# A change to a kernel

A Trainium2 kernel in Tile. Each change is traced through the code before it is run; then its result is given, and at the end why.

## The inputs

From the reference program:

~~~python
D_MODEL = 1024
BATCH = 1
SEQ = 256
DEPTH = 2
DEC_BATCH = 1
DEC_SEQ = 512
PAST_LEN = 128
N_META = 16
BLOCK = 128
WINDOW = 128
ROPE_THETA = 500000.0
MLA_HEADS = D_MODEL // 64
MLA_NOPE = 64
MLA_ROPE = 32
MLA_V = 64
MLA_KV_RANK = 4 * MLA_NOPE
MLA_Q_RANK = 3 * MLA_KV_RANK
GQA_Q_HEADS = 16
GQA_KV_HEADS = 4
GQA_GROUP = GQA_Q_HEADS // GQA_KV_HEADS
GQA_HEAD_DIM = D_MODEL // GQA_Q_HEADS
GQA_ROT = GQA_HEAD_DIM // 4
D_FF = 4 * D_MODEL
N_MLA_LAYERS = (DEPTH + 1) // 2
N_GQA_LAYERS = DEPTH // 2
DN_ALPHA = (2.0 * DEPTH) ** 0.25
DN_BETA = (8.0 * DEPTH) ** -0.25
LN_EPS = 1e-5
RMS_EPS = 1e-6
NEG_INF = -1e30
kernel_name = 'hybrid_mla_swa_sink_encoder'
_drawn_inputs = setup_inputs
def setup_inputs(seed: int = 0) -> dict:
    key = jax.random.key(seed)
    ks = jax.random.split(key, 20)
    def nrm(k, shape, scale):
        return jax.random.normal(k, shape, jnp.float32) * scale
    d = D_MODEL
    a, g = N_MLA_LAYERS, N_GQA_LAYERS
    qkv_out = (GQA_Q_HEADS + 2 * GQA_KV_HEADS) * GQA_HEAD_DIM
    return {
        'x_prompt': nrm(ks[0], (BATCH, SEQ, d), 1.0),
        'x_sample': nrm(ks[1], (DEC_BATCH, DEC_SEQ, d), 1.0),
        'meta_tokens': nrm(ks[2], (N_META, d), 1.0),
        'mla_w_in': nrm(ks[3], (a, d, MLA_Q_RANK + MLA_KV_RANK + MLA_ROPE), d ** -0.5),
        'mla_g_q': 1.0 + nrm(ks[4], (a, MLA_Q_RANK), 0.02),
        'mla_w_uq': nrm(ks[5], (a, MLA_Q_RANK, MLA_HEADS * (MLA_NOPE + MLA_ROPE)), MLA_Q_RANK ** -0.5),
        'mla_g_kv': 1.0 + nrm(ks[6], (a, MLA_KV_RANK), 0.02),
        'mla_w_ukv': nrm(ks[7], (a, MLA_KV_RANK, MLA_HEADS * (MLA_NOPE + MLA_V)), MLA_KV_RANK ** -0.5),
        'mla_w_o': nrm(ks[8], (a, MLA_HEADS * MLA_V, d), DN_BETA * (MLA_HEADS * MLA_V) ** -0.5),
        'gqa_w_qkv': nrm(ks[9], (g, d, qkv_out), d ** -0.5),
        'gqa_sink': nrm(ks[10], (g, GQA_Q_HEADS), 0.5),
        'gqa_w_o': nrm(ks[11], (g, GQA_Q_HEADS * GQA_HEAD_DIM, d), DN_BETA * (GQA_Q_HEADS * GQA_HEAD_DIM) ** -0.5),
        'mlp_w1': nrm(ks[12], (DEPTH, d, D_FF), d ** -0.5),
        'mlp_w2': nrm(ks[13], (DEPTH, D_FF, d), DN_BETA * D_FF ** -0.5),
        'ln1_g': 1.0 + nrm(ks[14], (DEPTH, d), 0.02),
        'ln1_b': nrm(ks[15], (DEPTH, d), 0.02),
        'ln2_g': 1.0 + nrm(ks[16], (DEPTH, d), 0.02),
        'ln2_b': nrm(ks[17], (DEPTH, d), 0.02),
    }
def setup_inputs(seed=0):
    import zlib
    import numpy as np
    out = dict(_drawn_inputs(seed))
    spreads = {}
    factors = {'meta_tokens': 3.944, 'mla_g_q': 8.0, 'mla_g_kv': 8.0, 'gqa_sink': 22.857}
    for name, (base, spread) in spreads.items():
        noise = np.random.default_rng([zlib.crc32(name.encode()), seed]).standard_normal(out[name].shape)
        drawn = base * np.exp(spread * noise) if base else spread * noise
        out[name] = __import__('jax').numpy.asarray(drawn.astype(out[name].dtype))
    for name, factor in factors.items():
        out[name] = (out[name] * factor).astype(out[name].dtype)
    return out
~~~

## The kernel

This version passes the check below. Parts that the changes do not touch are left out, as marked.

~~~python
import math
from contextlib import ExitStack
from types import SimpleNamespace
import numpy as np
import concourse.bass as bass
import concourse.tile as tile
from concourse import mybir
from concourse._compat import with_exitstack
from concourse.masks import make_identity
F32 = mybir.dt.float32
F32R = mybir.dt.float32r
AF = mybir.ActivationFunctionType
# ... lines 13 to 15 left out
P = 128
D = 1024
NT = 800
META = 16
HALF = 400
# ... lines 21 to 62 left out
        self.tag, self.make, self.t, self.left, self.fresh, self.after = tag, make, t, 0, True, ()
# ... lines 64 to 76 left out
        h.after = set()
# ... lines 78 to 83 left out
    def task(self, engine, cost, run, reads=(), writes=(), new=(), port=False, ends=(), other=None):
        n, deps, held = len(self.tasks), set(), {}
        for x in (*reads, *writes):
            while isinstance(x, tuple):
                x = x[0]
            if isinstance(x, Held):
                held[id(x)] = x
        for h in new:
            self.turns[h.tag].append(h)
        for x in reads:
            w, r = self.last.setdefault(x, [[], []])
            deps.update(w)
            r.append(n)
        for x in writes:
            w, r = self.last.setdefault(x, [[], []])
            deps.update(r or w)
            self.last[x] = [[n], []]
        for h in held.values():
            h.left += 1
            deps.update(h.after)
        for h in ends:
            h.after.add(n)
        self.tasks.append((engine, cost, run, deps - {n}, list(held.values()), port or engine == "POOL"))
        self.ways.append([(engine, cost, run)] + ([other] if other else []))
# ... lines 108 to 119 left out
        at = {id(h): h.t for v in self.given.values() for h in v}
# ... lines 121 to 182 left out
        after = [[] for _ in range(n)]
# ... lines 184 to 223 left out
        self.begin, self.at, self.took = best[1:]
# ... lines 225 to 247 left out
class Weights:
# ... lines 249 to 254 left out
    def load(self, parts=1):
        nc = self.nc
        i = self.next
        key, src, n, where = self.specs[i]
# ... lines 259 to 294 left out
def tile_encoder(ctx: ExitStack, tc: tile.TileContext, ins: dict, y):
    nc = tc.nc
    V, S, G = nc.vector, nc.scalar, nc.gpsimd
# ... lines 298 to 340 left out
    def use(key, src, n=1024, where=None):
# ... lines 342 to 349 left out
    def mm3(out, lh, ll, rh, rl, start, stop, **kw):
        nc.tensor.matmul(out, lh, rh, start=start, stop=False, **kw)
        nc.tensor.matmul(out, lh, rl, start=False, stop=False, **kw)
        nc.tensor.matmul(out, ll, rh, start=False, stop=stop, **kw)
# ... lines 354 to 369 left out
        S.activation(out, out, AF.Sqrt, bias=eps, scale=D / count)
# ... lines 371 to 393 left out
    with ExitStack() as st:
# ... lines 395 to 451 left out
        def pair_weights(o):
# ... lines 453 to 459 left out
            def parts_to(dst, src):
                hi, lo = [dst[:, i].rearrange("p (k m) -> p k m", m=P) for i in range(2)]
# ... lines 462 to 515 left out
        def pair(o, u, w22, steps):
# ... lines 517 to 521 left out
            X, Y, Z = [ps_w(f"in{n}{o}")[:, :HALF] for n in "xyz"]
# ... lines 523 to 581 left out
    DVE, ACT, POOL = lambda n: 150 + 1.05 * n, lambda n: 170 + 0.835 * n, lambda n: 185 + 1.67 * n
    MM = {400: 183, 384: 174, 272: 126, 264: 122, 256: 119}
    def both(*names):
        return [(x, y) for x in names for y in ("hi", "lo")]
# ... lines 586 to 590 left out
        def split_to(out, view, name, reads, n, ends=()):
# ... lines 592 to 596 left out
        def weights(src, nm, tag="wsp", make=None):
# ... lines 598 to 607 left out
        def layer_norm(nm, hf, z, n, gi, bi, ss, out, name, tag, st=(), ends=()):
# ... lines 609 to 628 left out
                def run():
                    for i in range(n // g):
                        nc.tensor.matmul(sb.t[:g, i : i + 1], v.t[:, i * g : (i + 1) * g], ones, start=True, stop=True)
# ... lines 632 to 636 left out
                def run():
                    for i in range(n // g):
                        nc.tensor.matmul(rb.t[:, i * g : (i + 1) * g], rst[:g, i : i + 1].to_broadcast([g, P]), ident[:g, :g], start=True, stop=True)
# ... lines 640 to 665 left out
    Q, K = [
# ... lines 667 to 693 left out
    def attention0():
        plan = Plan(
            {"wsp": NWSP, "wraw": WRAW, "w": 4, "s": 2, "qy": 2, "qsh": 2, "v0": 2, "v1": 2, "nm": 6, "rs": 6, "p": PROBS, "pt": 2, "ptm": 2, "sqa": 6, "xr": 3},
            {
                "wsp": lambda k: WSP[k],
                "w": lambda k: ps_w(f"wa_{k}"),
                "s": lambda k: ps_s(f"sa_{k}"),
# ... lines 701 to 703 left out
        plan.busy = {"DVE": 1500.0, "ACT": 1500.0, "POOL": 6000.0}
        t = steps(plan)
        new, split_to, layer_norm = t.new, t.split_to, t.layer_norm
        st1 = plan.stage("output", open_output)
        st2 = plan.stage("hidden", open_hidden)
# ... lines 709 to 714 left out
        def project(w, nk, width, off, act, cols, n, name, ends=()):
# ... lines 716 to 771 left out
            def run():
                for b in (b0, b0 + 1):
                    o = (b - b0) * 256
                    for k in range(2):
                        a = c0 + META + b * P
                        r = [w.t[:, i, 512 + k * 256 : 768 + k * 256] for i in range(2)]
                        mm3(ps.t[:, o : o + 256], ckv[0][:, k, a : a + P], ckv[1][:, k, a : a + P], r[0], r[1], k == 0, k == 1)
# ... lines 779 to 785 left out
            def run():
                for k in range(2):
                    r = [w.t[:, i, 512 + k * 256 : 768 + k * 256] for i in range(2)]
                    mm3(ps.t[:META, :256], ckv[0][:, k, :META], ckv[1][:, k, :META], r[0], r[1], k == 0, k == 1)
# ... lines 790 to 795 left out
            def run():
                for i, (q0, qm) in enumerate(cols):
                    nc.tensor.matmul(st.t[:qm, i : i + 1], ssq[:, q0 : q0 + qm], ones, start=True, stop=True)
# ... lines 799 to 823 left out
        def soft(s, p, u, j, c, es, no):
# ... lines 825 to 830 left out
            nm, rs = (new(x, lambda x=x: ap.tile([106, 2], F32, tag=x, name=f"{x}{nm_}", bufs=6)) for x in ("nm", "rs"))
# ... lines 832 to 835 left out
            def scores():
                i = 0
                for e in es:
                    rows = slice(0, 96) if e == 0 else slice(0, P)
# ... lines 840 to 857 left out
            else:
                plan.task("DVE", DVE(544), lambda: V.tensor_reduce(nm.t[:qm], ps.t[:qm, :2, :T], axis=AX.X, op=ALU.max, negate=True), reads=[ps], writes=[nm], new=[nm])
                plan.task("DVE", 210, lambda: V.tensor_scalar(nm.t[:qm], nm.t[:qm], sc, None, ALU.mult), reads=[nm, "rq"], writes=[nm])
                for e in range(2):
                    plan.task(
                        "ACT", 660,
                        lambda e=e: S.activation(pt.t[:qm, e, :T], ps.t[:qm, e, :T], AF.Exp, bias=nm.t[:qm, e : e + 1], scale=sc, accum_out=rs.t[:qm, e : e + 1]),
                        reads=[ps, nm, "exp"], writes=[(pt, e), (rs, e)], new=[pt, rs] if e == 0 else [],
                    )
                plan.task("DVE", 165, lambda: V.reciprocal(rs.t[:qm], rs.t[:qm]), reads=[(rs, 0), (rs, 1)], writes=[rs])
            for x, e in enumerate(es):
# ... lines 869 to 874 left out
                w = T - META
                if (s, e) in SCALE_DVE:
                    on, cost = "DVE", 220 + 0.52 * w
                    f = lambda row=row, r=r: V.tensor_scalar(row()[:, META:T], row()[:, META:T], r(), None, ALU.mult)
                else:
                    on, cost = "POOL", POOL(w)
                    f = lambda row=row, r=r, w=w: G.tensor_tensor(row()[:, META:T], row()[:, META:T], r().to_broadcast([qm, w]), ALU.mult)
                plan.task(on, cost, f, reads=[rs], writes=[(pt, x)], port=True)
            return pt
        def unit(s, p, u, no):
# ... lines 885 to 892 left out
            parts = [(j, c, es) for j, c in enumerate(UNITS[s][u]) for es in groups]
# ... lines 894 to 896 left out
            def turn(i):
# ... lines 898 to 901 left out
                def run():
                    if s == 1:
                        src = [pt.t[:qm].rearrange("p a b -> p (a b)")[:, META + k * P : META + (k + 1) * P] for k in range(4)]
                    else:
                        src = [pt.t[:qm, x, META + k * P : META + (k + 1) * P] for x in range(2) for k in range(2)]
                    for k in range(4):
                        nc.tensor.transpose(ps.t[:, k * qm : (k + 1) * qm], src[k], ident[:qm, :qm])
                plan.task("PE", 4 * 0.9 * qm, run, reads=[(pt, x) for x in range(len(es))], writes=[ps], new=[ps])
                def copy():
                    x = ps.t[:, : 4 * qm]
                    if s == 1:
                        return S.copy(PT.t[:, es[0], :, cols], x.rearrange("p (k q) -> p k q", q=qm))
                    return S.copy(PT.t[:, :, :2, cols], x.rearrange("p (e k q) -> p e k q", q=qm, e=2))
                plan.task("ACT", ACT(4 * qm), copy, reads=[ps], writes=[(PT, j, e) for e in es], new=[PT] if i == 0 else [])
            def tmeta():
                ps = new("w")
                def run():
                    for e in range(2):
                        nc.tensor.transpose(ps.t[:, e * qx : (e + 1) * qx], pk[e][:qx], ident[:qx, :qx])
                plan.task("PE", 200, run, reads=[("pk", no % 3, e, j) for e in range(2) for j in range(3)], writes=[ps], new=[ps])
                plan.task(
                    "ACT", ACT(2 * qx), lambda: S.copy(PTm.t[:, :, :qx], ps.t[:, : 2 * qx].rearrange("p (e q) -> p e q", q=qx)),
                    reads=[ps], writes=[PTm], new=[PTm],
                )
            def avs():
                vt, vm, ps = V_[s, g], vmz[g % 2], new("w")
                h0 = 128 * r
                def run():
                    av = ps.t
                    for k in range(nb):
                        for e in range(2):
                            nc.tensor.matmul(
                                av[64 * e : 64 * e + 64, :n],
                                vt.t[:, k, h0 + 64 * e : h0 + 64 * e + 64],
                                PT.t[:, e, k, :n],
                                start=k == 0, stop=False, skip_group_check=True,
                            )
                    for j, (qa, qm) in enumerate(ch):
                        for e in range(2):
                            nc.tensor.matmul(
                                av[64 * e : 64 * e + 64, qa - q0 : qa - q0 + qm],
                                vm[:, j, h0 + 64 * e : h0 + 64 * e + 64],
                                PTm.t[:, e, :qm],
                                start=False, stop=j == nq - 1, skip_group_check=True,
                            )
                reads = [*[(PT, j, e) for j in range(nq) for e in range(2)], PTm, *[(vt, b) for b in range(0, nb, 2)], *[("vm", g % 2, c) for c in range(3)]]
                plan.task("PE", nb * 1.69 * n + nq * 175 + 200, run, reads=reads, writes=[ps], new=[ps], ends=[st2])
                if s == 0:
                    cuts = [(0, 272, 0, 0)]
                elif u == 0:
                    cuts = [(0, META, 1, 128), (META, 144, 0, 272), (144, 272, 1, 0), (272, 318, 1, 144)]
                else:
                    cuts = [(318, 528, 1, 190)]
                for a, b, hf, d in cuts:
                    plan.task(
                        "ACT", ACT(b - a), lambda a=a, b=b, hf=hf, d=d: S.copy(acc[:, hf, p, d : d + b - a], ps.t[:, a - q0 : b - q0]),
# ... lines 958 to 964 left out
        def osplit(hf, k):
            split_to(
                lambda: (a0["O"][0][:, hf, k], a0["O"][1][:, hf, k]), lambda: acc[:, hf, k], ("o", hf, k), [st1, *pieces_of[hf, k]], HALF,
            )
        def residual(hf, o):
# ... lines 970 to 983 left out
            stages = [] if hf == 0 and o < 4 else [st2]
            plan.task(
                "SP", 1500, lambda: nc.sync.dma_start(view(), ins["xT1"][o, :, hf * HALF : (hf + 1) * HALF]),
                reads=stages, writes=[part_], new=[x] if fresh else [], ends=[] if stages else [st2],
# ... lines 988 to 990 left out
        def out_steps(hf, o):
# ... lines 992 to 996 left out
            def step(ks):
                def run():
                    O = a0["O"]
                    for k in ks:
                        a = k * P
                        mm3(view(), w.t[:, 0, a : a + P], w.t[:, 1, a : a + P], O[0][:, hf, k], O[1][:, hf, k], k == 0, k == 7)
                plan.task("PE", 3 * len(ks) * MM[HALF], run, reads=[w, *both(w, *[("o", hf, k) for k in ks])], writes=[ps], new=[ps] if ks[0] == 0 else [])
                if ks[-1] < 7:
                    return
                plan.task(
                    "DVE", DVE(HALF), lambda: V.scalar_tensor_tensor(z[:, o], x(), ALPHA, view(), ALU.mult, ALU.add),
                    reads=[ps, part_], writes=[("acc", hf, o)], ends=[] if stages else [st2],
                )
                if o:
                    on, e, cost = ("POOL", G, POOL(HALF)) if o < POOL_SUMS else ("DVE", V, DVE(HALF))
                    s = lambda: a0["late" if hf else "ss"]
                    plan.task(
                        on, cost, lambda: e.tensor_tensor(s(), z[:, 0] if o == 1 else s(), z[:, o], ALU.add),
                        reads=[("acc", hf, o), *([("acc", hf, 0)] if o == 1 else []), st2 if hf else st1], writes=[("ss", hf)], port=True,
# ... lines 1016 to 1030 left out
        for p in range(8):
            for s in (0, 1):
# ... lines 1033 to 1039 left out
                seq = [(f, tr, i == len(x[0]) - 1, x[2]) for x in units for i, (f, tr) in enumerate(zip(x[0], x[1]))]
# ... lines 1041 to 1056 left out
                for i, (f, tr, is_last, lt) in enumerate(seq):
# ... lines 1058 to 1091 left out
        mean, sums, scale = layer_norm("a0", 0, acc[:, 0], HALF, 0, 1, lambda: a0["ss"], lambda o: (a0["h"][0][:, 0, o], a0["h"][1][:, 0, o]), "h", "sqa", [st2])
# ... lines 1093 to 1110 left out
    def h2_tile(mp, nm, n):
        return mp.tile([P, 2, n], F32R, tag="h2", name=f"h2_{nm}", bufs=14)
    def mlp_middle(mp, sqp, late_sum, T, n, l, tiles, yt=None, txs=None, ends=None):
        plan = Plan(
            {"wsp": NWSP, "wraw": WRAW, "wx": 1, "w22": 1, "h2": 14, "sq": 6, "w": 8, "fo": 2, "fs": 1},
            {
                "h2": lambda k: h2_tile(mp, f"{l}_{k}", n),
                "sq": lambda k: sq_tile(sqp, f"{l}_{k}"),
                "wsp": spare([x for _, x in W.ready.values()]),
# ... lines 1120 to 1125 left out
        ENGINE = {"DVE": V, "POOL": G}
        plan.busy = {"DVE": 1300.0, "ACT": 300.0, "POOL": 300.0}
        st = plan.stage("end", lambda: open_end())
        c0 = (0, 0) if l == 0 else (META, 0)
        def new(tag, make=None):
            return plan.held(tag, make)
        def weights(nm):
            return new("wsp")
        def either(w, f, **kw):
            plan.task("POOL", POOL(w), lambda: f(G), other=("DVE", DVE(w), lambda: f(V)), **kw)
        def raw(src, nm, tag="wraw"):
            w = src.shape[-1]
            if tag == "wraw":
                r = new(tag, lambda: wp.tile([P, 1024], F32, tag="wraw", name=f"wraw{nm}", bufs=WRAW))
            else:
                r = new(tag, lambda: mp.tile([P, 1024], F32, tag=tag, name=f"{tag}{nm}", bufs=1))
            plan.task("SP", 3.6 * w, lambda: nc.sync.dma_start(r.t[:, :w], src), writes=[(r, 0), (r, 1)], new=[r])
            return r
        def bank(nm):
            return new("w")
        def tmp(nm):
# ... lines 1147 to 1150 left out
            def run():
                o, x, y = get()
                ENGINE[engine].tensor_tensor(o, x, y, op)
            plan.task(engine, cost, run, reads=[*a, *b], writes=out)
        def split_weights(dst, dc, src, sc):
            w = dc.stop - dc.start
            plan.task(
                "ACT", 210 + 0.82 * w, lambda: S.copy(dst.t[:, 0, dc], src.t[:, sc]),
                reads=parts(src, sc), writes=[(p, "hi") for p in parts(dst, dc)], new=[dst] if dst.fresh else [],
            )
            dst.fresh = False
            plan.task(
                "DVE", 160 + 1.04 * w,
                lambda: V.tensor_tensor(dst.t[:, 1, dc], src.t[:, sc], dst.t.bitcast(F32)[:, 0, dc], ALU.subtract),
                reads=[*parts(src, sc), *[(p, "hi") for p in parts(dst, dc)], dst], writes=[(p, "lo") for p in parts(dst, dc)], port=True,
            )
        def wparts(h, c):
            return [h, *[(p, x) for p in parts(h, c) for x in ("hi", "lo")]]
# ... lines 1169 to 1173 left out
        lo, hi = slice(0, 512), slice(512, 1024)
        def up_weights(j):
# ... lines 1176 to 1179 left out
            split_weights(ua, lo, a, lo)
            weight_add((a, lo), (a, lo), (b, lo), ALU.subtract, 512)
            weight_add((b, lo), (b, lo), (b, hi), ALU.add, 512)
            split_weights(ua, hi, b, lo)
            weight_add((b, lo), (b, hi), (a, lo), ALU.subtract, 512)
            split_weights(ub, lo, b, lo)
            weight_add((b, lo), (a, hi), (b, lo), ALU.subtract, 512)
            split_weights(ub, hi, b, lo)
            split_weights(uc, lo, a, lo)
            split_weights(uc, hi, a, hi)
            split_weights(w22, lo, b, hi)
            return ua, ub, uc, w22
        def split_hidden(c):
            d = new("h2")
            plan.task("ACT", 530, lambda: S.copy(d.t[:, 0], c.t[:, :n]), reads=[c], writes=[(d, "hi")], new=[d])
            plan.task(
                "DVE", 570, lambda: V.tensor_tensor(d.t[:, 1], c.t[:, :n], d.t.bitcast(F32)[:, 0], ALU.subtract),
                reads=[c, (d, "hi")], writes=[(d, "lo")], port=True,
# ... lines 1198 to 1217 left out
        def layer_norm():
            z = acc[:, 1]
            gi, bi = (0, 1) if l == 0 else (4, 5)
            pieces = [(0, HALF, 0)] if l == 0 else [(0, P, 0), (P + META, HALF, P)]
# ... lines 1222 to 1225 left out
            def mean():
                plan.task("PE", 690, lambda: nc.tensor.matmul(pm.t[:, :HALF], part, total.t, start=True, stop=True), reads=[total], writes=[pm], new=[pm])
                for o in range(8):
# ... lines 1229 to 1231 left out
                    if o > 1:
                        v = vs[o % 2]
                        on, cost = ("POOL", 852) if o in POOL_SQUARES else ("DVE", 570)
# ... lines 1235 to 1239 left out
                def run():
                    for i in range(4):
                        nc.tensor.matmul(st.t[:100, i : i + 1], v.t[:, i * 100 : (i + 1) * 100], ones, start=True, stop=True)
# ... lines 1243 to 1245 left out
            def scale():
                def run():
                    for i in range(4):
                        nc.tensor.matmul(rb.t[:, i * 100 : (i + 1) * 100], rst[:100, i : i + 1].to_broadcast([100, P]), ident[:100, :100], start=True, stop=True)
                plan.task("PE", 760, run, reads=["rst"], writes=[rb], new=[rb])
                for o in range(8):
                    key = ("acc", 1, o)
                    plan.task("DVE", 570, lambda o=o: V.tensor_tensor(z[:, o], z[:, o], rb.t[:, :HALF], ALU.mult), reads=[rb, key], writes=[key])
                    for a, b, d in pieces:
                        plan.task(
                            "ACT", 185 + 0.82 * (b - a),
                            lambda o=o, a=a, b=b, d=d: S.activation(z[:, o, d : d + b - a], z[:, o, a:b], AF.Identity, bias=gb[:, bi, o : o + 1], scale=gb[:, gi, o : o + 1]),
# ... lines 1258 to 1261 left out
        def split_in(X, at, src, name, reads):
            hi, lo = [x[at] for x in X]
            view = src if callable(src) else lambda: src
            plan.task("ACT", 530, lambda: S.copy(hi, view()), reads=reads, writes=[(name, "hi")])
            plan.task("DVE", 570, lambda: V.tensor_tensor(lo, view(), hi.bitcast(F32), ALU.subtract), reads=[*reads, (name, "hi")], writes=[(name, "lo")], port=True)
# ... lines 1267 to 1281 left out
        def acts(name, i, ks):
            return [((name, i, k), x) for k in ks for x in ("hi", "lo")]
        def up_slab(j, hf, w, steps=(range(8),), between=None):
            ps, d = bank(f"uf{l}_{j}{hf}"), tmp(f"f{l}_{j}{hf}")
            for i, ks in enumerate(steps):
                def run(ks=ks):
                    for k in ks:
                        a = k * P
                        mm3(ps.t[:, :n], w.t[:, 0, a : a + P], w.t[:, 1, a : a + P], h[0][:, hf, k, :n], h[1][:, hf, k, :n], k == 0, k == 7)
# ... lines 1291 to 1296 left out
        def residual():
            tr = {}
            def transposes(hf, q):
# ... lines 1300 to 1302 left out
                    def run(ps=ps, a=a):
                        for o in range(4):
                            nc.tensor.transpose(ps.t[:, o * P : (o + 1) * P], acc[:, hf, 4 * q + o, a : a + P], ident)
                    plan.task("PE", 460, run, reads=[("acc", hf, 4 * q + o) for o in range(4)], writes=[ps], new=[ps])
                for i, (t, x) in enumerate([(0, 0), (1, 0)] if q == 0 else [(2, 0), (0, 1), (1, 1), (2, 1)]):
# ... lines 1308 to 1316 left out
        def up_pair(j, operands, beside=None, over=()):
# ... lines 1318 to 1320 left out
            def product(ps, w, c, X, k0, start, stop, fresh):
                x = X[0]
                def run():
                    for k in range(4):
                        a = c.start + k * P
                        mm3(
                            ps.t[:, :n], w.t[:, 0, a : a + P], w.t[:, 1, a : a + P], x[0][:, k0 + k, :n], x[1][:, k0 + k, :n],
                            start and k == 0, stop and k == 3, skip_group_check=True,
                        )
                reads = [*wparts(w, c), *acts(X[1], X[2], range(k0, k0 + 4))]
                plan.task("PE", 12 * MM, run, reads=reads, writes=[ps], new=[ps] if fresh else [], ends=over)
            def copy(d, ps, f=AF.Copy):
                plan.task("ACT", 500, (lambda: S.copy(d.t[:, :n], ps.t[:, :n])) if f is AF.Copy else (lambda: S.activation(d.t[:, :n], ps.t[:, :n], f)), reads=[ps], writes=[d], new=[d])
# ... lines 1334 to 1345 left out
            X, Y, Z = bank(f"ux{l}_{j}"), bank(f"uy{l}_{j}"), bank(f"uz{l}_{j}")
# ... lines 1347 to 1353 left out
            product(X, ua, lo, B[1], 0, True, False, True)
            copy(a, X)
            product(Y, ua, hi, Ts[0], 0, True, False, True)
            copy(e, Y)
            product(X, ub, lo, Ts[1], 0, False, False, False)
            copy(b, X)
            product(Y, ub, hi, B[0], 4, False, True, False)
# ... lines 1361 to 1364 left out
            product(X, uc, lo, Ts[2], 0, False, False, False)
# ... lines 1366 to 1371 left out
            product(Z, uc, hi, B[1], 4, True, True, True)
# ... lines 1373 to 1380 left out
            product(X, w22, lo, B[0], 0, False, True, False)
            copy(r, X, AF.Relu)
# ... lines 1383 to 1387 left out
        def down_weights(g, npair):
            w = 512 * npair
            c = slice(0, w)
            src = ins[f"w2b_{l}"][g]
            A11, A21, A22 = (raw(src[x, :, :w], f"{l}d{g}{x}") for x in range(3))
# ... lines 1393 to 1401 left out
            A12 = raw(src[3, :, :w], f"{l}d{g}3", "wx" if l else "wraw")
# ... lines 1403 to 1420 left out
        def down_group(g, ops, pairs):
            W7 = {}
            X, Y, Z = ([bank(f"{x}{l}_{g}{q}") for q in range(NQ)] for x in "xyz")
            def part(x, banks, start, stop, r, hf, ps):
                w = W7[x]
                for q in range(NQ):
                    def run(q=q):
                        for p in ps:
                            op, s, e = ops[p], start and p == 0, stop and p == len(ops) - 1
                            if l == 0:
                                a = p * 512 + q * P
                                mm3(banks[q].t[:, :n], w.t[:, 0, a : a + P], w.t[:, 1, a : a + P], op[x].t[:, 0], op[x].t[:, 1], s, e, skip_group_check=True)
                            else:
                                a = slice(p * 512, (p + 1) * 512)
                                t = slice(q * P, (q + 1) * P)
                                mm3(banks[q].t, op[x].t[:, 0, t], op[x].t[:, 1, t], w.t[:, 0, a], w.t[:, 1, a], s, e, skip_group_check=True)
                    reads = [*wparts(w, slice(512 * ps[0], 512 * (ps[-1] + 1))), *[(ops[p][x], y) for p in ps for y in ("hi", "lo")]]
# ... lines 1438 to 1460 left out
        def down_first():
# ... lines 1462 to 1466 left out
            def reads(w, hf):
                return [*wparts(w, c), *[(F[k, hf], x) for k in range(4) for x in ("hi", "lo")]]
            if l == 0:
                for i in range(4):
                    w = tile(i)
                    for hf, oo in [(hf, oo) for hf in range(2) for oo in range(2)]:
                        ps, o = bank(f"da{i}{oo}{hf}"), 2 * i + oo
                        def run(w=w, ps=ps, hf=hf, oo=oo):
                            for k in range(4):
                                x, a = F[k, hf].t, k * 256 + oo * P
                                mm3(ps.t[:, :n], w.t[:, 0, a : a + P], w.t[:, 1, a : a + P], x[:, 0], x[:, 1], k == 0, k == 3)
# ... lines 1478 to 1480 left out
            for r in range(2):
                ws = [tile(2 * r + i) for i in range(2)]
                banks = {}
                for i, t in [(i, t) for t in range(6) for i in range(2)] if r == 0 else [(i, t) for a in (0, 3) for i in range(2) for t in range(a, a + 3)]:
# ... lines 1485 to 1491 left out
                    def run(w=ws[i], ps=banks[t], i=i, t=t):
                        tok = slice(t % 3 * P, (t % 3 + 1) * P)
                        for k in range(2):
                            x, a = F[2 * i + k, t // 3].t, slice(k * 512, k * 512 + 512)
                            mm3(ps.t, x[:, 0, tok], x[:, 1, tok], w.t[:, 0, a], w.t[:, 1, a], i == k == 0, i == k == 1, skip_group_check=True)
# ... lines 1497 to 1519 left out
        for g, js in enumerate(GROUPS):
# ... lines 1521 to 1527 left out
        def end(t):
# ... lines 1529 to 1537 left out
            def piece(i):
                c, ps = pieces[i], bank(f"e{t}{i}")
                r, w = c.start // 512, c.stop - c.start
                def run():
                    for k in range(4):
                        wk, a, x = last[2 * r + k // 2].t, k % 2 * 512 + c.start - 512 * r, tiles[LAST + k][hf].t
                        mm3(ps.t[:, :w], x[:, 0, tok], x[:, 1, tok], wk[:, 0, a : a + w], wk[:, 1, a : a + w], k == 0, k == 3)
                reads = [x for v in last[2 * r : 2 * r + 2] for x in wparts(v, slice(0, 1024))]
                reads += [(tiles[LAST + k][hf], x) for k in range(4) for x in ("hi", "lo")]
# ... lines 1547 to 1562 left out
            def norm():
                out, rs = new("fo", lambda: fin["pool"].tile([P, D], F32, tag="fo", name=f"fo{t}", bufs=2)), ("rs", t)
                if through:
                    stats = [("sm", t, i, a // 256) for i, c in enumerate(pieces) for a in range(c.start, c.stop, 256)]
# ... lines 1567 to 1582 left out
                for i, c in enumerate(pieces):
# ... lines 1584 to 1588 left out
                for i, c in enumerate(pieces):
# ... lines 1590 to 1607 left out
        else:
# ... lines 1609 to 1615 left out
            for t, (piece, norm, n_) in enumerate(steps_):
# ... lines 1617 to 1624 left out
        for i, w in enumerate(ahead):
# ... lines 1626 to 1637 left out
    H = [[xs[hf].tile([P, 8, HALF], F32R, tag=f"hb{hf}{i}", name=f"hb{hf}{i}") for i in range(2)] for hf in range(2)]
# ... lines 1639 to 1644 left out
    at = {}
    def open_projections():
# ... lines 1647 to 1649 left out
        at["Q"] = [qop.tile([P, 2, 2, NT], F32R, tag=f"q{i}", name=f"q1_{i}") for i in range(4)]
        at["K"] = [kvp.tile([P, 2, NT], F32R, tag=f"k1{i}", name=f"k1{i}") for i in range(2)]
        at["V"] = kvp.tile([P, 6, 256], F32, tag="v1", name="v1")
        at["Vm"] = kvp.tile([P, 2, 2, 2, 2, 64], F32, tag="vm1", name="vm1")
        G.memset(at["Vm"], 0.0)
# ... lines 1655 to 1680 left out
    def attention1():
        plan = Plan(
            {"wsp": NWSP, "wraw": WRAW, "wh": 1, "w": 8, "sqb": 6, "ssb": 1, "ssc": 1, "sqc": 6, "rt": 2, "sh": 1, "sma": 4, "smb": 3, "pta": 2, "ptb": 2,
             "rm": 4, "nm": 4, "rs": 4, "es": 4, "pk": 4, "ptm": 2, "mask": 1},
# ... lines 1685 to 1691 left out
        plan.busy = {"DVE": 700.0, "ACT": 700.0, "POOL": 300.0}
        t = steps(plan)
        new, split_to, weights, layer_norm = t.new, t.split_to, t.weights, t.layer_norm
        st1 = plan.stage("projections", open_projections)
        st2 = plan.stage("attention", open_attention)
        st3 = plan.stage("wide", open_wide)
# ... lines 1698 to 1701 left out
        def down(hf, o, between=None):
            w, ps, a0 = wd[o // 2], new("w"), o % 2 * P
            def run():
                for k in range(4):
                    t, a = tiles[LAST + k][hf], k * 256 + a0
                    mm3(ps.t[:, :HALF], w.t[:, 0, a : a + P], w.t[:, 1, a : a + P], t[:, 0], t[:, 1], k == 0, k == 3)
            plan.task("PE", 12 * MM[HALF], run, reads=[w, *both(w)], writes=[ps], new=[ps], ends=[st1])
            z = acc[:, hf]
            plan.task("DVE", DVE(HALF), lambda: V.tensor_tensor(z[:, o], z[:, o], ps.t[:, :HALF], ALU.add), reads=[ps], writes=[("acc", hf, o)])
            if o:
                sb_ = ssb[hf]
                if o == 1:
                    plan.task("POOL", POOL(HALF), lambda: G.tensor_tensor(sb_.t, z[:, 0], z[:, 1], ALU.add), reads=[("acc", hf, 0), ("acc", hf, 1)], writes=[("ss", hf), sb_], new=[sb_])
                else:
                    on, e, cost = ("POOL", G, POOL(HALF)) if o < POOL_SUMS else ("DVE", V, DVE(HALF))
                    plan.task(on, cost, lambda: e.tensor_tensor(sb_.t, sb_.t, z[:, o], ALU.add), reads=[("acc", hf, o), sb_], writes=[("ss", hf)], port=True)
        def out_b(hf):
            return lambda o: (H[hf][0][:, o], H[hf][1][:, o])
        mean0, sums0, scale0 = layer_norm("b0", 0, acc[:, 0], HALF, 2, 3, lambda: ssb[0].t, out_b(0), "H", "sqb", [ssb[0]], [st2])
        mean1, sums1, scale1 = layer_norm("b1", 1, acc[:, 1], HALF, 2, 3, lambda: ssb[1].t, out_b(1), "H", "sqb", [ssb[1]], [st2])
        made = set()
        def rope(kind, c, hf, w):
            c0 = META if kind == "q" and hf == 0 else 0
            n = HALF - c0
            ps = new("w")
            end = [st2, st3] if hf == 0 else [st3]
            cols = slice(hf * HALF + c0, (hf + 1) * HALF)
            def out():
                if kind == "q":
                    q = at["Q"][c // 2]
                    return q[:, 0, c % 2, cols], q[:, 1, c % 2, cols]
                return at["K"][0][:, c, cols], at["K"][1][:, c, cols]
            def step(ks):
                def run():
                    for k in ks:
                        a = k * P
                        mm3(ps.t[:, :n], w.t[:, 0, a : a + P], w.t[:, 1, a : a + P], H[hf][0][:, k, c0:], H[hf][1][:, k, c0:], k == 0, k == 7)
                plan.task("PE", 6 * MM[n], run, reads=[w, *both(w, *[("H", hf, k) for k in ks])], writes=[ps], new=[ps] if ks[0] == 0 else [], ends=end)
                if ks[-1] < 7:
                    return
                rt = new("rt", lambda: xs[1].tile([P, HALF], F32, tag="rt", name=f"rt{kind}{c}{hf}", bufs=2))
                sh = new("sh", lambda: xs[1].tile([P, HALF], F32, tag="sh", name=f"sh{kind}{c}{hf}", bufs=1))
                plan.task(
                    "DVE", DVE(n), lambda: V.tensor_tensor(rt.t[:, :n], ps.t[:, :n], cos1[hf][:, c0:], ALU.mult),
                    reads=[ps, ("rope", 0, hf)], writes=[rt], new=[rt], ends=end,
                )
                plan.task("DVE", DVE(n), lambda: V.stream_shuffle(sh.t[:, :n], ps.t[:, :n], SWAP8), reads=[ps], writes=[sh], new=[sh])
                plan.task(
                    "POOL", 197 + 2.1 * n, lambda: G.tensor_tensor(sh.t[:, :n], sh.t[:, :n], sin1[hf][:, c0:], ALU.mult),
                    reads=[sh, ("rope", 1, hf)], writes=[sh], ends=end,
                )
                plan.task("DVE", DVE(n), lambda: V.tensor_tensor(rt.t[:, :n], rt.t[:, :n], sh.t[:, :n], ALU.add), reads=[rt, sh], writes=[rt], port=True)
# ... lines 1754 to 1780 stand in the diff
            return steps
        mask = new("mask", lambda: at["c"].tile([P, MASK_W - MASK_OFF[1]], F32, tag="mask", name="mask"))
        def scores(cp, b):
            assert {("q", 2 * cp + i, b // 3) for i in range(2)} <= made
            q0, k0, w, mo, kbs, _ = BLOCKS[b]
            hf = b // 3
            gp2 = cp // 2
            wide = w == HALF
            nm_ = f"{cp}{b}"
            ap = lambda: at["c"]
            if wide:
                SM = new("smb", lambda: at["b"].tile([P, 4 * HALF], F32, tag="smb", name=f"smb{nm_}", bufs=3))
            else:
                SM = new("sma", lambda: at["a"].tile([P, 4 * 272 + 256], F32, tag="sma", name=f"sma{nm_}", bufs=4))
            rm, nm, rs, es = (new(x, lambda x=x: ap().tile([P, 4], F32, tag=x, name=f"{x}{nm_}", bufs=4)) for x in ("rm", "nm", "rs", "es"))
            pk = new("pk", lambda: ap().tile([P, P], F32, tag="pk", name=f"pk{nm_}", bufs=4))
            kh = sorted({0 if k0 < HALF else 1, 0 if k0 + w <= HALF else 1})
            stages = [st2, st3] if wide else [st2]
            sm = lambda: SM.t[:, : 4 * w].rearrange("p (i w) -> p i w", w=w)
            hs = slice(4 * cp, 4 * cp + 4)
            for ci in range(2):
                ps = [new("w") for _ in range(2)]
                def run(ci=ci, ps=ps):
                    Q, K = at["Q"][cp], at["K"]
                    for x, (i, j) in enumerate(((0, 0), (0, 1), (1, 0))):
                        for gi in range(2):
                            rows = slice(64 * gi, 64 * gi + 64)
                            nc.tensor.matmul(ps[gi].t[:, :w], Q[rows, i, ci, q0 : q0 + P], K[j][rows, gp2, k0 : k0 + w], start=x == 0, stop=x == 2)
                reads = both(("q", 2 * cp + ci, hf), *[("k", gp2, x) for x in kh])
                plan.task("PE", 3 * (120 if w == 272 else 181) + 100 * (1 - ci), run, reads=[st1, *reads], writes=ps, new=ps, ends=[st4])
                for gi in range(2):
                    i = 2 * gi + ci
                    def run(i=i, ps=ps[gi]):
                        mk = at["mask0"] if b == 0 else mask.t[:, MASK_OFF[b] - MASK_OFF[1] : MASK_OFF[b] - MASK_OFF[1] + w]
                        V.tensor_tensor_reduce(sm()[:, i], ps.t[:, :w], mk, 1.0, -3e38, ALU.add, ALU.max, rm.t[:, i : i + 1])
                    plan.task(
                        "DVE", 190 + 1.05 * w, run, reads=[ps[gi], *stages, *([mask] if b else [])], writes=[(SM, i), (rm, i)],
# ... lines 1818 to 1820 left out
            plan.task(
                "DVE", 160, lambda: V.scalar_tensor_tensor(nm.t, rm.t, -GSCALE, at["nsink"][:, hs], ALU.mult, ALU.min),
                reads=[(rm, i) for i in e4], writes=[nm], new=[nm], ends=[st4],
            )
            plan.task("DVE", 160, lambda: V.tensor_tensor(es.t, at["sink"][:, hs], nm.t, ALU.add), reads=[nm], writes=[es], new=[es])
            for i in e4:
                plan.task(
                    "ACT", 260 + 0.835 * w,
                    lambda i=i: S.activation(sm()[:, i], sm()[:, i], AF.Exp, bias=nm.t[:, i : i + 1], scale=GSCALE, accum_out=rs.t[:, i : i + 1]),
                    reads=[nm, (SM, i)], writes=[(SM, i), (rs, i)], new=[rs] if i == 0 else [], ends=[st4],
# ... lines 1831 to 1835 left out
            if mo + 32 > w:
                pad = [(SM, "pad")]
                plan.task("POOL", 150, lambda: G.memset(SM.t[:, 4 * w : 4 * w + 16], 0.0), writes=pad)
# ... lines 1839 to 1850 left out
            for i in e4:
                if i in GQA_POOL:
                    f = lambda i=i: G.tensor_tensor(sm()[:, i], sm()[:, i], rs.t[:, i : i + 1].to_broadcast([P, w]), ALU.mult)
                else:
                    f = lambda i=i: V.tensor_scalar(sm()[:, i], sm()[:, i], rs.t[:, i : i + 1], None, ALU.mult)
                on, cost = ("POOL", POOL(w)) if i in GQA_POOL else ("DVE", 220 + 0.52 * w)
                plan.task(on, cost, f, reads=[(rs, "r")], writes=[(SM, i)], port=True, ends=[st4])
            return SM, pk
        def transposes(cp, b, SM, pk):
# ... lines 1860 to 1862 left out
            slots = [(gi, k, ci) for gi in range(2) for k in range(nk) for ci in range(2)]
# ... lines 1864 to 1870 left out
            plan.task("ACT", ACT(P), lambda ps=ps: S.copy(PTm.t, ps.t[:, :P]), reads=[ps], writes=[PTm], new=[PTm], ends=[st4])
            for x, s0 in enumerate(range(0, len(slots), 4)):
                ps = new("w")
                def run(s0=s0, ps=ps):
                    for n, (gi, k, ci) in enumerate(slots[s0 : s0 + 4]):
                        a = (2 * gi + ci) * w + kbs[k][1]
                        nc.tensor.transpose(ps.t[:, n * P : (n + 1) * P], SM.t[:, a : a + P], ident)
                reads = [(SM, 2 * gi + ci) for gi, _, ci in slots[s0 : s0 + 4]]
                plan.task("PE", 440, run, reads=reads, writes=[ps], new=[ps], ends=[st4])
                plan.task("ACT", ACT(512), lambda s0=s0, ps=ps: S.copy(PT.t[:, s0 * P : s0 * P + 512], ps.t), reads=[ps], writes=[(PT, x)], new=[PT] if x == 0 else [], ends=[st4])
            return PT, PTm, nk
        def outputs(cp, b, PT, PTm, nk):
# ... lines 1883 to 1885 left out
            def run():
                av = ps.t
                for k in range(nk):
                    for gi in range(2):
                        gc = (2 * gp2 + gi) * 64
                        a = (gi * nk + k) * 256
                        nc.tensor.matmul(
                            av[64 * gi : 64 * gi + 64, :256], at["V"][:, kbs[k][0], gc : gc + 64], PT.t[:, a : a + 256],
                            start=k == 0, stop=False, skip_group_check=True,
                        )
                for ci in range(2):
                    for gi in range(2):
                        z = av[64 * gi : 64 * gi + 64, ci * P : (ci + 1) * P]
                        nc.tensor.matmul(z, at["Vm"][:, ms, gp2, ci, gi], PTm.t, start=False, stop=True, skip_group_check=True)
            reads = [*[(PT, x) for x in range(nk)], PTm, *[("v", k[0]) for k in kbs], *[("vm", ms, x) for x in range(4)]]
            plan.task("PE", 435 * (nk + 1) + 110, run, reads=reads, writes=[ps], new=[ps], ends=[st4])
            out = lambda: (at["Q"][cp][:, 0, :, q0 : q0 + P], at["Q"][cp][:, 1, :, q0 : q0 + P])
            split_to(out, lambda: ps.t[:, :256].rearrange("p (c q) -> p c q", q=P), ("o", cp, b), [ps], 256)
        ssc = new("ssc", lambda: at["q"].tile([P, HALF], F32, tag="ssc", name="ssc"))
        def project(hf, o, w):
            c0, n = (META, NH) if hf == 0 else (0, HALF)
            ps = new("w")
            z = acc[:, hf, :, c0:]
            def step(ks):
                def run():
                    cols = slice(hf * HALF + c0, (hf + 1) * HALF)
                    for k in ks:
                        a, O = k * P, at["Q"][k // 2]
                        mm3(ps.t[:, :n], w.t[:, 0, a : a + P], w.t[:, 1, a : a + P], O[:, 0, k % 2, cols], O[:, 1, k % 2, cols], k == 0, k == 7)
                reads = both(*[("o", cp, 3 * hf + b) for cp in {k // 2 for k in ks} for b in range(3)])
                plan.task("PE", 3 * len(ks) * MM[n], run, reads=[w, *both(w), *reads], writes=[ps], new=[ps] if ks[0] == 0 else [])
                if ks[-1] == 7:
                    plan.task("DVE", DVE(n), lambda: V.scalar_tensor_tensor(z[:, o], z[:, o], ALPHA, ps.t[:, :n], ALU.mult, ALU.add), reads=[ps], writes=[("acc", hf, o)])
                    if o:
                        on, e, cost = ("POOL", G, POOL(n)) if o < POOL_SUMS else ("DVE", V, DVE(n))
# ... lines 1921 to 1924 left out
                            on, cost, lambda: e.tensor_tensor(s(), z[:, 0] if o == 1 else s(), z[:, o], ALU.add),
                            reads=reads, writes=[*place, ("ss", 2 + hf)], new=place if hf == 0 and o == 1 else [], port=True,
                            )
            return [lambda ks=ks: step(ks) for ks in (range(k, k + 2) for k in range(0, 8, 2))]
        wq = lambda c, x="": weights(ins["w_q"][c], f"q{c}{x}")
        for hf in range(2):
            for x, t in enumerate((cos1, sin1)):
                plan.task("SP", 1400, lambda x=x, t=t, hf=hf: nc.sync.dma_start(t[hf], ins["rope1"][x][:, hf * HALF : (hf + 1) * HALF]), writes=[("rope", x, hf)])
        after0 = {0: mean0, 4: sums0, 5: scale0}
        for o in range(8):
            down(0, o)
        for o in range(8):
            down(1, o)
            if o in after0:
                after0[o]()
        two = [rope("q", c, 0, wq(c)) for c in range(2)]
        for f in [f for x in zip(*two) for f in x]:
            f()
# ... lines 1943 to 1958 stand in the diff
        for c in range(2):
            w = weights(ins["w_k"][c], f"k{c}")
            for hf in range(2):
                for f in rope("k", c, hf, w):
                    f()
        plan.task("SP", 3700, lambda: nc.sync.dma_start(mask.t, ins["mask"][:, MASK_OFF[1] :]), reads=[st2], writes=[mask], new=[mask])
        behind = BEHIND_T + BEHIND_A
        def fill():
            wv = [weights(ins["w_v"][i], f"v{i}b") for i in range(2)]
            for f in values(1, wv):
                yield 24 * MM[256], f, 0
            for c in range(FIRST_Q):
                w = wq(c, "b")
                for f in rope("q", c, 1, w):
                    yield 6 * MM[HALF], f, 0
            for o in range(8):
                w = weights(ins["w_o1"][o], f"o0{o}")
                for i, f in enumerate(project(0, o, w)):
# ... lines 1977 to 2004 left out
        mean2, sums2, scale2 = layer_norm("c0", 0, acc[:, 0, :, META:], NH, 4, 5, lambda: ssc.t[:, :NH], lambda o: (at["h"][0][:, 0, o], at["h"][1][:, 0, o]), "h", "sqc", [ssc, st4])
        after1 = {(0, 3): mean2, (2, 2): sums2, (3, 0): scale2}
        for o in range(8):
            w = weights(ins["w_o1"][o], f"o1{o}")
            for i, f in enumerate(project(1, o, w)):
# ... lines 2010 to 2032 left out
    ends = ExitStack()
# ... lines 2034 to 2067 left out
def _layout(a):
# ... lines 2069 to 2092 left out
    wv = _cols(w[:, 1280:], 8)
    d["w_v"] = np.stack([wv[:, :4], wv[:, 4:]])
# ... lines 2095 to 2098 left out
    for l in range(2):
        d[f"w1_{l}"] = chunks(a["mlp_w1"][l])
        w2 = a["mlp_w2"][l]
        rows = lambda j, c=slice(None): w2[j * 128 : (j + 1) * 128, c]
# ... lines 2103 to 2105 left out
        else:
            halves = (slice(0, 512), slice(512, 1024))
            for x, j in (("a", 0), ("c", LAST)):
                d[f"w2{x}_1"] = np.stack([np.stack([rows(k, c), rows(k + 1, c)], axis=1) for c in halves for k in range(j, j + 4, 2)])
        w = np.zeros((len(GROUPS), 4, 128, 2, 512), np.float32)
        for g, js in enumerate(GROUPS):
            for p, j in enumerate(js):
                for x, (r, c) in enumerate(((0, 0), (1, 0), (1, 1), (0, 1))):
                    w[g, x, :, p] = rows(j + c, slice(r * 512, (r + 1) * 512))
# ... lines 2115 to 2126 left out
def kernel(**inputs):
# ... lines 2128 to 2133 left out
    for name, a in arrays.items():
        feed[f"in_{name}_dram"] = a
        ins[name] = nc.dram_tensor(f"in_{name}_dram", a.shape, mybir.dt.from_np(a.dtype), kind="ExternalInput").ap()
    y = nc.dram_tensor("out_dram", (768, D), F32, kind="ExternalOutput").ap()
# ... lines 2138 to 2142 left out
~~~

## The check

Each version is built for the chip and then run in the instruction-level simulator with its race detector on. The run must end, and the outputs must be finite and agree with the reference within bounds. A version can fail by a data race, a semaphore race, a deadlock, NaN or inf, wrong values, a read of memory that it has not written, or a refusal by the build. The simulator fills memory that was never written with NaN and refuses most reads of bytes that still belong to an earlier tile. Tile gives a tile its slot at its first write; tiles of one tag take their slots in the order in which the code first writes them, while other ready work may be reordered; a deadlock over slots is found when the kernel is built. The race detector takes semaphore waits and drains, with what follows from them, as order. Queue order serves between TensorE's matmuls and transposes, except in the row-tile case below; on another engine it does not order a compute instruction's write after an earlier compute instruction's read, whatever the distance. It also counts as data races, when nothing orders them, two engines on one PSUM bank and 32-partition quadrant, reads included; two matmuls from different row tiles of one tiling mode into one bank and quadrant; and two Pool instructions in which different Q7 cores both read or both write the same 16 partitions, the cores being counted from each operand's start partition. A wait on an engine's compute instruction covers its earlier compute instructions. Most reads of SBUF or PSUM bytes last written under another tensor's name are refused, padding included.

## Change 1, to the kernel above

~~~diff
--- before.py
+++ after.py
@@ -1754,27 +1754,38 @@
                 split_to(out, lambda: rt.t[:, :n], (kind, c, hf), [rt, st1], n, ends=[st3])
                 made.add((kind, c, hf))
             return [lambda ks=ks: step(ks) for ks in (range(k, k + 2) for k in range(0, 8, 2))]
+        def along(x):
+            return at["Q"][1][:, x, 1, HALF : HALF + 24 * META].rearrange("p (k m) -> p k m", m=3 * META)
+        def meta_along(hf):
+            a, b, d = ((0, META, 0), (128 - META, 128 + META, META))[hf]
+            for x, nm in enumerate(("hi", "lo")):
+                plan.task(
+                    "POOL", POOL(8 * (b - a)), lambda x=x: G.tensor_copy(along(x)[:, :, d : d + b - a], H[hf][x][:, :, a:b]),
+                    reads=[st1, *[(("H", hf, k), nm) for k in range(8)]], writes=[("Hm", nm)], ends=[st2, st3] if hf == 0 else [st3],
+                )
         def values(hf, wv):
             steps = []
-            for kind, i, a in [(("m", 0, 0), ("b", 0, 16), ("b", 1, 144), ("b", 2, 272)), (("b", 3, 0), ("m", 1, 128), ("b", 4, 144), ("b", 5, 272))][hf]:
+            for kind, i, a in [(("b", 0, 16), ("b", 1, 144), ("b", 2, 272)), (("m", 0, HALF), ("b", 3, 0), ("b", 4, 144), ("b", 5, 272))][hf]:
                 ps = new("w")
-                m = META if kind == "m" else P
-                def run(ps=ps, a=a, m=m):
+                m = 3 * META if kind == "m" else P
+                def run(ps=ps, a=a, m=m, kind=kind):
                     for k in range(8):
                         r = [wv[k // 4].t[:, x, (k % 4) * 256 : (k % 4 + 1) * 256] for x in range(2)]
-                        mm3(ps.t[:m, :256], H[hf][0][:, k, a : a + m], H[hf][1][:, k, a : a + m], r[0], r[1], k == 0, k == 7)
+                        l = [along(x)[:, k] if kind == "m" else H[hf][x][:, k, a : a + m] for x in range(2)]
+                        mm3(ps.t[:m, :256], l[0], l[1], r[0], r[1], k == 0, k == 7)
                 def step(kind=kind, i=i, ps=ps, run=run):
-                    reads = [*wv, *both(*wv), *both(*[("H", hf, k) for k in range(8)])]
+                    reads = [*wv, *both(*wv), *both(*[("H", hf, k) for k in range(8)]), *(both("Hm", ("q", 3, 1)) if kind == "m" else [])]
                     plan.task("PE", 24 * MM[256], run, reads=reads, writes=[ps], new=[ps], ends=[st2, st3] if hf == 0 else [st3])
                     if kind == "b":
                         plan.task("ACT", ACT(256), lambda: S.copy(at["V"][:, i], ps.t[:, :256]), reads=[ps, st1], writes=[("v", i)])
                         return
-                    for ci, gi in ((0, 0), (0, 1), (1, 0), (1, 1)):
+                    for i, ci, gi in [(i, ci, gi) for i in range(2) for ci in range(2) for gi in range(2)]:
                         x = 2 * ci + gi
                         rows = slice(32 * x, 32 * x + META)
-                        src = lambda: ps.t[:META, :256].rearrange("p (a b c) -> p a b c", a=2, b=2)
+                        r0 = 32 * i
+                        src = lambda r0=r0: ps.t[r0 : r0 + META, :256].rearrange("p (a b c) -> p a b c", a=2, b=2)
                         plan.task(
-                            "ACT", 290, lambda ci=ci, gi=gi, rows=rows: S.copy(at["Vm"][rows, i, :, ci, gi], src()[:, :, gi]),
+                            "ACT", 290, lambda i=i, ci=ci, gi=gi, rows=rows, src=src: S.copy(at["Vm"][rows, i, :, ci, gi], src()[:, :, gi]),
                             reads=[ps, st1], writes=[("vm", i, x)],
                         )
                 steps.append(step)
@@ -1943,16 +1954,18 @@
         wv = [weights(ins["w_v"][i], f"v{i}") for i in range(2)]
         for i, f in enumerate(values(0, wv)):
             f()
-            if i == 1:
+            if i == 0:
                 mean1()
+        meta_along(0)
         for c in range(2, 8):
             w = wq(c)
             for i, f in enumerate(rope("q", c, 0, w)):
                 f()
-                if (c, i) == (2, 0):
+                if (c, i) == (2, 1):
                     sums1()
-                if (c, i) == (2, 2):
+                if (c, i) == (2, 3):
                     scale1()
+                    meta_along(1)
             if c >= FIRST_Q:
                 for f in rope("q", c, 1, w):
                     f()
~~~

### Trace

1. The diff, in order.
 - New `along(x)`: a view of `at["Q"][1]`, index `[:, x, 1, 400:784]`, seen as 8 x 48.
 - New `meta_along(hf)`: two Pool copies from `H[hf][x]` into that view, named `("Hm", "hi"/"lo")`, ending st2/st3.
 - `values`: the meta item leaves half 0 and becomes the first item of half 1, with m = 48. Its operand is `along`, its reads gain `"Hm"` and `("q", 3, 1)`, and it makes eight ACT copies from PSUM rows 0 and 32 into `Vm`.
 - Call site: `mean1` moves to i == 0, `sums1` to (2, 1), `scale1` to (2, 3). `meta_along(0)` follows `values(0)`, and `meta_along(1)` follows `scale1`.

2. View bounds. `at["Q"]` tiles are `[P, 2, 2, NT]` with NT = 800. `HALF + 24 * META` is 400 + 384 = 784, inside 800, and 8 chunks of 48 fill 384 exactly. In one partition the columns of k = 0 are 400..447, of k = 4 are 592..639, and of k = 7 are 736..783. No space is added.

3. Does every column get written before the matmul? For hf = 0, (a, b, d) = (0, 16, 0) fills columns 0..15 of each k from H[0] columns 0..15. For hf = 1, (112, 144, 16) fills 16..47 from H[1] columns 112..143. All 48 are covered, under the same tile's name. Rows 32..47 of the product come from H[1] columns 128..143, the same columns that the old `("m", 1, 128)` read. Rows 0..15 come from the old `("m", 0, 0)` columns. Rows 16..31 are ordinary tokens that nothing copies out.

4. Legality of the copies. Source and destination are SBUF, F32R on both sides, shape [128, 8, 16] or [128, 8, 32], starting at partition 0. Pool can do this: the Trainium skill's GPSIMD page lists `tensor_copy` and forbids only PSUM. Both operands start at partition 0, so core k serves the same 16 partitions on read and write, and two adjacent Pool copies share no partition between different cores. A dtype-preserving copy of already rounded hi and lo values keeps them.

5. Plan order of the copies. `meta_along` reads `(("H", hf, k), nm)`, the same keys that `both(("H", hf, k))` forms. `scale0()` is called in the `down(1, o)` loop, before `meta_along(0)`, and `scale1()` directly before `meta_along(1)`. So the writers are registered first. The second write of `("Hm", "hi")` finds no reader in `last` and takes `w`, the first copy, as a dependency. A reader of `"Hm"` therefore follows both. `reads=[st1, ...]` puts the opening of `at["Q"]` before the lambda runs.

6. Can H's memory be taken away early? The half-0 copy is in `ends` of st2 and st3, the half-1 copy in st3. `deps.update(h.after)` takes the enders registered so far. A printed st2 reader after the change, the `mask` DMA, is registered after `meta_along(0)`. The meta matmul no longer touches H[0], and it still names st3. Tile adds the real waits on release.

7. Does something else write the borrowed columns while they are in use? They belong to q chunk 3, half 1: `rope("q", 3, 1)` writes `q[:, 0/1, 1, 400:800]`. The meta step reads `(("q", 3, 1), "hi"/"lo")`. If rope is registered later, its split takes that reader as a dependency (`deps.update(r or w)`), so the overwrite follows the matmul. In `fill`, `values(1, wv)` is yielded before `rope("q", c, 1, w)` for `c in range(FIRST_Q)`. That closes the case when FIRST_Q is above 3. With FIRST_Q at 3 or below, the c = 3 trip would write these columns before `values(1)` reads them. The constant is left out, so the printed lines do not show this fault. The added `("q", 3, 1)` read fits only the first case. Attention outputs also write `at["Q"][1]`, but only after scores that assert the q chunks are made.

8. Matmul operands. `along(x)[:, k]` is [128, 48], contiguous, stationary. The moving operand is `r`, [128, 256]. The output `ps.t[:48, :256]` is 1 KiB of one bank, in quadrants 0 and 1. k runs 0..7 with start on the first of 24 matmuls and stop on the last, one group in its bank. The weights `wv` for the second half load the same `ins["w_v"][i]`, so meta row 0 meets the weights it met before.

9. The eight ACT copies. For i = 0, r0 = 0; for i = 1, r0 = 32, so the source rows are 0..15 or 32..47. `src()[:, :, gi]` is [16, 2, 64], and `at["Vm"][rows, i, :, ci, gi]` is [16, 2, 64] at rows 0, 32, 64 or 96. `i`, `ci`, `gi`, `rows`, `src` and `r0` are bound as defaults, so late binding does not bite. In the "b" branch `i` is the step's parameter, and the branch returns before the loop rebinds it. ScalarE may read PSUM at partition 32, and no other engine needs the bank until release.

10. Who reads `Vm[:, 0]`, now written later? `outputs` reads `("vm", ms, x)`. If an output of an early block were registered before the meta step, it would use the memset zeros, giving wrong values. The meta item is first in `values(1)`, and `fill` yields `values(1)` first. The pipeline delays outputs by `BEHIND_T + BEHIND_A`, and fill work goes between. The loop that pulls from `fill` is left out, so the exact trip cannot be counted. Block 2's window plausibly needs v[3], also produced only by `values(1)`, so the loop already keeps such an order for some blocks. The printed lines show no violation.

11. Moved norm calls. `values(0)` has three steps, so i == 0 exists. `rope` returns four steps, so (2, 1) and (2, 3) exist. Order mean1, sums1, scale1 is kept, and every half-1 reader of H follows scale1, since `rope("q", 2, 1)`, if used, comes after the inner loop. Banks under tag "w" still turn in task order. No added wait points backward.

12. Weighing. Shapes, coverage, dependencies and engine rules close on printed lines. The riskiest new access is the borrowed q chunk 3, closed by the `("q", 3, 1)` read and by `values(1)` leading `fill`, subject to FIRST_Q. Next is the late `Vm[:, 0]`, subject to the unprinted drain loop. The forecast is that the check will be met, with wrong values as the likeliest alternative.

Verdict before the run: it passes the check (chance of passing: 77 in 100).

### Result

The version passed the check. It also gave the right result on a Trainium2 chip.

## Why change 1 passed

A near version read memory that it had not written, or went out of bounds:

~~~text
RuntimeError: Attempt to read data for sbuf tensor hb10_9547 (id: 674) accessed memory that's potentially conflicting with
  - h0_5178 (line 689, id: 544)
  - h1_5179 (line 689, id: 545)
~~~

From that version to this one:

~~~diff
--- before.py
+++ after.py
@@ -1757,11 +1757,11 @@
         def along(x):
             return at["Q"][1][:, x, 1, HALF : HALF + 24 * META].rearrange("p (k m) -> p k m", m=3 * META)
-        def meta_along():
+        def meta_along(hf):
+            a, b, d = ((0, META, 0), (128 - META, 128 + META, META))[hf]
             for x, nm in enumerate(("hi", "lo")):
-                for hf, a, b, d in ((0, 0, META, 0), (1, 128 - META, 128 + META, META)):
-                    plan.task(
-                        "POOL", POOL(8 * (b - a)), lambda x=x, hf=hf, a=a, b=b, d=d: G.tensor_copy(along(x)[:, :, d : d + b - a], H[hf][x][:, :, a:b]),
-                        reads=[st1, *[(("H", hf, k), nm) for k in range(8)]], writes=[("Hm", nm)], ends=[st2, st3] if hf == 0 else [st3],
-                    )
+                plan.task(
+                    "POOL", POOL(8 * (b - a)), lambda x=x: G.tensor_copy(along(x)[:, :, d : d + b - a], H[hf][x][:, :, a:b]),
+                    reads=[st1, *[(("H", hf, k), nm) for k in range(8)]], writes=[("Hm", nm)], ends=[st2, st3] if hf == 0 else [st3],
+                )
         def values(hf, wv):
             steps = []
@@ -1957,5 +1957,5 @@
             if i == 0:
                 mean1()
-        meta_along()
+        meta_along(0)
         for c in range(2, 8):
             w = wq(c)
@@ -1966,4 +1966,5 @@
                 if (c, i) == (2, 3):
                     scale1()
+                    meta_along(1)
             if c >= FIRST_Q:
                 for f in rope("q", c, 1, w):
~~~

The easiest place to break is the half-1 copy, which needs `H[1]` written. In `task`, a read takes its dependencies from `self.last` when it is registered: `w, r = self.last.setdefault(x, [[], []])` and `deps.update(w)`. A reader registered before its writer gets no edge to it. This rule comes from the code.

In the near version `meta_along()` stood after the `values(0, wv)` loop and registered both halves there. `scale1()`, which registers the writers of `("H", 1, k)`, came only at `(c, i) == (2, 3)`. The half-1 copy therefore depended on `st1` and not on the writes. The message fits: the refused read is of `hb10`, which by `name=f"hb{hf}{i}"` is `H[1][0]`, while its bytes still conflicted with `h0` and `h1`. It does not name the instruction, but the half-1 Pool copies are the only readers of `H[1]` that the diff to the passing version moves.

Here `meta_along(1)` follows `scale1()` directly, so the writers are in `self.last`. `meta_along(0)` stays early, where `scale0()` has already run through `after0`; it can then register its `ends` on st2 before the `mask` DMA.

The borrowed columns 400 to 783 of `at["Q"][1]` hold because `values(1, wv)` reads `("q", 3, 1)` and leads `fill`, provided that the left-out `FIRST_Q` is above 3.

The trace in hindsight. The forecast was right. Step 5 decided it: it placed `scale0()` and `scale1()` before the two copies and concluded that the writers are registered first, which is exactly what the near version lacked for half 1. Step 11 checked the moved norm calls in the same way.



Step 7 rested on the left-out `FIRST_Q`; right values mean that `rope("q", 3, 1)` did not overwrite the columns before the meta matmul. Step 10 rested on the left-out loop that draws from `fill`, with a guess about block 2; the pass shows that no output used `Vm[:, 0]` before its copies. Neither possible fault is in the passing version.

To carry over. When a change adds a reader to a plan that takes dependencies at registration, check that each half's writer is registered before the new task, and split a combined helper's halves accordingly.
